# A change to a kernel

A Trainium2 kernel in raw Bass. Each change is traced through the code before it is run; then its result is given, and at the end why.

## The inputs

From the reference program:

~~~python
D_MODEL = 2048
BATCH = 1
SEQ = 256
DEPTH = 1
MIX_WIDTH = D_MODEL
POOL_WIDTH = MIX_WIDTH // 2
RWKV_WIDTH = MIX_WIDTH - POOL_WIDTH
POOL_WINDOWS = (2, 4, 8, 16)
N_POOL_GROUPS = len(POOL_WINDOWS)
POOL_GROUP = POOL_WIDTH // N_POOL_GROUPS
HEAD_SIZE = 64
N_RWKV_HEADS = RWKV_WIDTH // HEAD_SIZE
D_DECAY_LORA = 64
D_AAA_LORA = 64
D_MV_LORA = 32
D_GATE_LORA = 160
D_FF = 4 * D_MODEL
D_PLE = 256
NORM_EPS = 1e-6
GN_EPS = 64e-5
SHIFT_WIDTH = 3 * RWKV_WIDTH + D_DECAY_LORA + D_AAA_LORA + D_GATE_LORA
IN_WIDTH = POOL_WIDTH + SHIFT_WIDTH
GLA_HEADS = 4
GLA_DK = D_MODEL // 16
GLA_DV = D_MODEL // 8
GLA_GATE_RANK = 16
GLA_GATE_TAU = 16.0
GLA_CHUNK = 64
CONV_WIDTH = 4
NSA_HEADS = 8
NSA_KV_HEADS = 2
NSA_GROUP = NSA_HEADS // NSA_KV_HEADS
NSA_HEAD_DIM = 128
CMP_BLOCK = 32
CMP_STRIDE = 16
CMP_HIDDEN = 128
SEL_BLOCK = 64
SEL_TOPK = 16
WINDOW = 512
Q_BLOCK = 128
D_FF_2 = -(-8 * D_MODEL // (3 * 256)) * 256
EPS = 1e-6
NEG = -1e30
GLA_QK = GLA_HEADS * GLA_DK
def setup_inputs(seed=0):
    out = dict(first_inputs(seed))
    for name, value in second_inputs(seed + 1).items():
        if name != "x":
            out[name + "_2"] = value
    return out
def setup_inputs(seed=0):
    import zlib
    import numpy as np
    out = dict(_drawn_inputs(seed))
    spreads = {}
    factors = {'attn_norm': 3.089,
     'k_k': 6.054,
     'gn_g': 6.863,
     'gn_b': 6.575,
     'mlp_norm': 2.685,
     'ple_norm': 174.383,
     'attn_norm_g_2': 4.241,
     'gla_gate_w2_2': 3.24,
     'gla_gate_b_2': 64.0,
     'gla_norm_g_2': 6.719,
     'nsa_q_norm_g_2': 8.0,
     'nsa_kc_norm_g_2': 200.0,
     'nsa_ks_norm_g_2': 26.646,
     'nsa_kw_norm_g_2': 23.585,
     'cmp_k_pos_2': 8.0,
     'cmp_v_pos_2': 22.983,
     'ffn_norm_g_2': 12.669}
    for name, (base, spread) in spreads.items():
        noise = np.random.default_rng([zlib.crc32(name.encode()), seed]).standard_normal(out[name].shape)
        drawn = base * np.exp(spread * noise) if base else spread * noise
        out[name] = __import__('jax').numpy.asarray(drawn.astype(out[name].dtype))
    for name, factor in factors.items():
        out[name] = (out[name] * factor).astype(out[name].dtype)
    return out
~~~

## The kernel

This version passes the check below. Parts that the changes do not touch are left out, as marked.

~~~python
from contextlib import ExitStack
import numpy as np
import concourse.bass as bass
from concourse import mybir
F32 = mybir.dt.float32
ALU = mybir.AluOpType
ACT = mybir.ActivationFunctionType
AX = mybir.AxisListType.X
P = 128
T = 256
TT = T // P
D = 2048
KT = D // P
# ... lines 14 to 59 left out
    parts, at = constants(), 0
# ... lines 61 to 76 left out
SIGNALS = """
    w_used const_loaded zeroed rows_loaded norm_turned waup_loaded gup_loaded y_ready x_loaded sum_step
    out_stored w_low x_low rms_placed side_turned z_copied x1_low in_low head_sums wa_ready kk_squared head_acts
# ... lines 80 to 87 left out
    w_high x0_loaded x1_loaded n1_dve n1_act x1_high in_high wag_shifted lc_ready sd_ready gn_var gn_root
# ... lines 89 to 93 left out
def build(nc, inp, consts, out):
    ctx = ExitStack()
    places = {}
    def sbuf(name, shape, *r32_places):
        t = ctx.enter_context(nc.sbuf_tensor(name, shape, F32))
        at = nc.sbuf_base - 4 * int(np.prod(shape[1:]))
        places[name] = [(c, n, nc.alloc_sbuf_tensor_at(f"{name}_r{c}", [P, n], mybir.dt.float32r, offset=at + 4 * c))
                        for c, n in r32_places]
        return t
    def r32(ap, early=False):
        end = ap.offset + sum((n - 1) * step for step, n in list(ap.ap)[1:])
        known = places[ap.tensor.name]
        if ap.tensor.name == "arena":
            known = known[-EARLY:] if early else known[:-EARLY]
        for c, n, t in known:
            if c <= ap.offset and end < c + n:
                return bass.AP(tensor=t, offset=ap.offset - c, ap=[[n, P]] + [list(d) for d in ap.ap][1:])
    def high_of(ap, early=False):
        return r32(ap, early).bitcast(F32)
    xs = sbuf("xs", [P, TT, D])
    actT = sbuf("actT", [P, KT, T], (0, KT * T))
    ring = sbuf("ring", [P, 2, KT * CW], *((2048 * j, 2048) for j in range(8)))
# ... lines 116 to 125 stand in the diff
    R32_AT += [(SWL_AT, 56 * KT)]
    R32_AT += [(at // 8 * 8, n + 8) for at, n in ((Z_AT, 2048), (GA_AT, 2048))]
    EARLY = 2
    arena = sbuf("arena", [P, NA], *R32_AT)
    PS = ctx.enter_context(nc.psum_tensor("PS", [P, 8, 512], F32))
    S = {n: ctx.enter_context(nc.semaphore(n)) for n in SIGNALS.split()}
    def con(name):
        at, n = CONST_AT[name]
        return cst[:, at:at + n]
    def col(name, i=0):
        return pcol[:, COL[name] + i:COL[name] + i + 1]
    def split(v, dims):
        if len(dims) == 2:
            return v.rearrange("p (a b) -> p a b", a=dims[0])
        if len(dims) == 3:
            return v.rearrange("p (a b c) -> p a b c", a=dims[0], b=dims[1])
        if len(dims) == 4:
            return v.rearrange("p (a b c d) -> p a b c d", a=dims[0], b=dims[1], c=dims[2])
        return v
    def area(at, *dims):
        n = int(np.prod(dims))
        assert at + n <= NA, (at, dims)
        return split(arena[:, at:at + n], dims)
# ... lines 149 to 160 left out
    def unit_at(s, j):
        return ring[:, s, 2048 * j:2048 * (j + 1)]
    def half_at(s, q):
        return ring[:, s, 1024 * q:1024 * (q + 1)]
    def slot(s):
        return ring[:, s, :].rearrange("p (k n) -> p k n", k=KT)
    LO, HI = slice(0, C), slice(C, P)
    HALF = [LO, HI]
    ss, ms, sq, rs = (small[:, 2 * i:2 * i + 2] for i in range(4))
    gnm, gnv, gns = (small[:, 8 + 16 * i:24 + 16 * i] for i in range(3))
# ... lines 171 to 182 left out
    wag = area(AR_AT, KT, 288)
# ... lines 184 to 191 left out
    XH1, XL1 = ([unit_at(0, 2 * i + h).rearrange("p (k t) -> p k t", k=8) for h in range(2)] for i in range(2))
# ... lines 193 to 200 left out
    omu = small[:, 8:32]
# ... lines 202 to 208 left out
    bonus = zr
    Ytok = area(16 * ZW, TT, RW)
    waup = xflat[:, 0:RW]
    PW = T + 16
    ZP = xflat[:, RW:RW + HM * PW].rearrange("p (m t) -> p m t", m=HM)
    PB = [xflat[:, RW + HM * PW + i * PW:RW + HM * PW + (i + 1) * PW] for i in range(2)]
    SD = [area(SD_AT, HM, C), ring[:, 1, 0:HM * C].rearrange("p (m i) -> p m i", m=HM)]
    DIF = VM
    GT = area(B + 2048, HM, T)
    XN1 = area(B, TT, D)
    gain1 = small[:, 64:80]
    RB1 = area(AR_AT + 5632, T)
    chunk_sums = small[:, 56:64].rearrange("p (t c) -> p t c", t=TT)
    gain4 = small[:, 64:80]
    scaled_sums = small[:, 80:88].rearrange("p (t c) -> p t c", t=TT)
    rs_fin, rs_n4, rs_sq, rs_gate, rs_n5, scaled_ss = (small[:, 88 + 2 * i:90 + 2 * i] for i in range(6))
    SQ_AT = 26000
    square_out = area(SQ_AT, CW)
    diagonal = area(SQ_AT, TT, P)
    RB = con("levels")[:, 0:T]
    frow = area(25088, P)[0:16]
# ... lines 230 to 236 stand in the diff
    RQ = [area(8240 + 1024 * b, 4, T) for b in range(2)]
    pproj = area(8240, 4, 2, CW)
    ptok = area(AR_AT + 8192, TT, 256)
    pT = area(AR_AT + 8192, 2, T)
    fing = area(8240, 4, CW)
    TOK = {"n2": (HTH, HTL), "n3": (HTH, HTL), "n4": (XH, actT), "n5": (XH, HTL)}
    GC = 16 * (T + 3)
    ZG = area(0, 16, T + 3)
    LB = area(0, GH, T)
    WD = [area(1024 + 1024 * i, GH, T) for i in range(2)]
    Q1 = area(3072, GH, T)
    VTOK = area(0, TT, RW)
    KTOK = area(2048, TT, GH, GDK)
    GOQ = area(HTL_AT, 16, T)
    CV = area(GC + 4096, 16, T)
    OT = area(GC + 4096, TT, RW)
    XC = [area(10288 + 992 * i, CB, 31) for i in range(2)]
    actf = actT[:, :, :].rearrange("p k t -> p (k t)")
    gate_sb = split(actf[:, 3072:4096], (TT, CW))
    LRG, gates = area(16432, T), area(16688, TT, 24)
    LR = LRG[0:16]
    MX, SM, WT = (area(16736 + 48 * i, TT, 3, NH) for i in range(3))
    QSQ, KSQ = area(HTL_AT, 8, T), area(GC + 4096, 4, T)
# ... lines 260 to 263 left out
    SWH, SW = area(24064, KT, SWM), area(SWL_AT, KT, SWM)
# ... lines 265 to 269 left out
    GDEC = small[:, 8:8 + GH * NCH].rearrange("p (h c) -> p h c", h=GH)
# ... lines 271 to 280 left out
    PSW = [area(HIW_AT, 2, NH, P), area(XH_AT, 2, NH, T)]
# ... lines 282 to 285 left out
    HIO = [area(at, 1024) for at in (18944, 19968, HTL_AT, HTL_AT + 1024)]
# ... lines 287 to 291 left out
    def wcols(name, c0, n=CW, k0=0, nk=KT):
        return W[name].rearrange("(k p) n -> p k n", p=P)[:, k0:k0 + nk, c0:c0 + n]
    N_WAG, N_KRV, N_POOL, N_SMALL, N_OUT, N_F1, N_GATE = 0, 1, 7, 9, 10, 14, 46
    N_GLA, N_KCVC, N_KSVS, N_KWVW, N_GOQ, N_CMP, N_OUT2, N_REST2, N_F2, N_END = 50, 54, 55, 56, 57, 61, 62, 64, 66, 104
    F1_PARTS = 4
    F2_PARTS, F2_GROUPS = 3, 3
    F2_LAST = FF2 // CW - F2_PARTS * F2_GROUPS
    F2_N = 2 * F2_GROUPS + 4
    UNITS = {4: (0, 1, 2, 3), 3: (0, 1, 2), 2: (0, 2)}
    def used(n, i=None, per=2, unit=4):
        v = 4 * n + unit
        return v if i is None else i * (4 * per) + v
    def split_count(n, j, i=None, per=2):
# ... lines 305 to 307 left out
        return v if i is None else i * (4 * per) + v
# ... lines 309 to 311 left out
    def counts(units, j):
        q = units.index(j)
        return (units[q + 1] if q + 1 < len(units) else 4) - j
# ... lines 315 to 322 left out
    def _(sp):
        def load(n, dsts, srcs, i=None, per=2):
            for h in range(2):
                if n >= 2:
                    whole = n - 2 in (N_POOL, N_POOL + 1, N_SMALL)
                    sp.wait_ge(S["w_used"], used(n - 2, i, per, 4 if whole else 2 * (h + 1)))
                sp.dma_start(dsts[h], srcs[h]).then_inc(S[f"w_loaded{2 * (n % 2) + h}"], 16)
        def k_halves(n, name, c0, nc=CW, k0=0, nk=KT // 2, i=None, per=2, step=0, k_step=0):
# ... lines 331 to 340 left out
            load(n, dsts, srcs, i, per)
        def column_halves(n, name, c0, i=None, per=2, step=0):
            w = W[name].rearrange("(k p) n -> p k n", p=P)
            dsts, srcs = [], []
            for h in range(2):
                at = c0 + h * CW // 2
                dsts.append(ring[:, n % 2, 4096 * h:4096 * (h + 1)].rearrange("p (k n) -> p k n", k=KT))
                srcs.append(w[:, :, slice(at, at + CW // 2) if i is None else slice(i * step + at, i * step + at + CW // 2)])
            load(n, dsts, srcs, i, per)
# ... lines 350 to 360 left out
        for t, rows in enumerate(ROWS):
            at = 0
            for name, n in rows:
# ... lines 364 to 366 left out
                elif name == "mu_tail":
                    dst, src = prow[at:at + 1, t, 0:32], W["mu_shift"][26 * P:].unsqueeze(0)
                elif name == "r_k":
                    src = W["r_k"].rearrange("(r e) c -> r (e c)", e=2)
                elif name == "gla_conv_w_2":
# ... lines 372 to 376 left out
        def unit_load(n, j):
            if n > N_KRV:
                sp.wait_ge(S["w_used"], used(n - 1, unit=j + 1))
# ... lines 380 to 385 left out
            sp.dma_start(unit_at(1, j).rearrange("p (k n) -> p k n", k=8 if n < N_POOL else KT), src)\
# ... lines 387 to 389 left out
        sp.wait_ge(S["norm_turned"], KT // 2)
# ... lines 391 to 396 left out
        sp.wait_ge(S["w_used"], used(N_POOL + 1, unit=2))
        sp.dma_start(gup, W["g_up"][0:P]).then_inc(S["gup_loaded"], 16)
        sp.dma_start(gup2, W["g_up"][P:]).then_inc(S["gup_loaded"], 16)
        sp.wait_ge(S["w_used"], used(N_POOL + 1, unit=3))
# ... lines 401 to 403 left out
        sp.wait_ge(S["w_used"], used(N_SMALL))
        sp.dma_start(xs[:], xin).then_inc(S["x_loaded"], 16)
        for n in range(N_OUT + 1, N_F1):
            k_halves(n, "w_out", CW * (n - N_OUT))
        for i in range(F1_PARTS):
            for c in range(4):
                column_halves(N_F1 + c, "w_ffn_up", CW * c, i, 8, 4 * CW)
            for g in range(4):
                k_halves(N_F1 + 4 + g, "w_ffn_down", CW * g, i=i, per=8, k_step=KT)
        load_loop(N_GATE, 4, "w_ple_gate", 0)
        for i in range(2):
            for j in range(2):
                column_halves(N_GLA + j, "w_in_2", j * CW, i, step=2 * CW)
# ... lines 417 to 422 left out
        for n in range(N_OUT2, N_F2):
# ... lines 424 to 426 left out
        def ffn2_part(n, c0, groups, i=None):
            for m in range(groups):
                for j, name in enumerate(("w_gate_2", "w_up_2")):
                    column_halves(n + 2 * m + j, name, c0 + m * CW, i, F2_N, F2_GROUPS * CW)
            for g in range(4):
                k_halves(n + 2 * groups + g, "w_down_2", CW * g, k0=c0 // P, nk=(8, 4) if groups == 3 else 4,
                         i=i, per=F2_N, k_step=4 * F2_GROUPS)
        for i in range(F2_PARTS):
            ffn2_part(N_F2, 0, F2_GROUPS, i)
        ffn2_part(N_F2 + F2_PARTS * F2_N, F2_PARTS * F2_GROUPS * CW, F2_LAST)
# ... lines 437 to 441 left out
    def _(pe):
        def loaded(n, i=None):
            v = 16 * (n // 2 + 4)
            for h in range(2):
                pe.wait_ge(S[f"w_loaded{2 * (n % 2) + h}"], v if i is None else i * 16 + v)
        def rows_out(n, dst, m, k_tiles=KT, f0=0):
            for k in range(k_tiles):
                mm = pe.matmul(dst, slot(n % 2)[:, k, f0:f0 + m], actT[:, k, :], start=(k == 0), stop=(k == k_tiles - 1))
            return mm
        def chunk_rows(n, g, tiles=4):
            for f in range(tiles):
                mm = rows_out(n, half(g)[:, f, :], P, f0=f * P)
            return mm
        def three(dst, weights, tokens, first, last, early=False):
            (wh, wl), (xh, xl) = weights, tokens
            for q, (w, x) in enumerate(((wh, xh), (wh, xl), (wl, xh))):
                mm = pe.matmul(dst, r32(w, early), r32(x, early), start=first and q == 0, stop=last and q == 2)
            return mm
        def split_rows(n, g, tokens, i=None, per=2, fresh=None):
            xh, xl = tokens
            for j in range(4):
                pe.wait_ge(S["w_low"], split_count(n, j, i, per))
# ... lines 464 to 470 stand in the diff
                            pe.wait_ge(S["x_low"], XSPLIT[fresh] + 5 + k // 2)
                        c = slice(f * P, (f + 1) * P)
                        mm = three(pair[g][:, f, h * T:(h + 1) * T], (wh[:, k, c], wl[:, k, c]),
                                   (xh[:, k0 + k, :], xl[:, k0 + k, :]), k0 + k == 0, k0 + k == KT - 1)
                    if f:
                        mm.then_inc(S["w_used"], 1)
                    if fresh and j == 0 and f == (fresh == "n4"):
                        turn(fresh, 3)
        def turn(p, c):
            pe.wait_ge(S["sum_step"], CLOSES[p] + c + 1)
            banks = 2 if p == "n4" else 4
            for j in (2 * c, 2 * c + 1):
                if j >= banks:
                    pe.wait_ge(S["x_low"], XSPLIT[p] + j - banks + 1)
                for q in range(2):
                    for t in range(TT):
                        k = 2 * j + q
                        mm = pe.transpose(PS[:, 8 - banks + j % banks, q * T + t * P:q * T + (t + 1) * P],
                                          xs[:, t, k * P:(k + 1) * P], ident)
                mm.then_inc(S["norm_turned"], 1)
        def split_tokens(n, out, xh, xl, i=None, per=2, units=UNITS[4], ready=None, after=None):
            for q, j in enumerate(units):
# ... lines 493 to 499 stand in the diff
                        mm = three(out[:, t, :], (xh(x)[:, tok], xl(x)[:, tok]), (wh[:, k, :], wl[:, k, :]),
                                   x == 0, x == 4 * len(units) - 1)
                mm.then_inc(S["w_used"], counts(units, j))
                if after and q in after:
                    after[q]()
        def first_tokens():
            pe.wait_ge(S["const_loaded"], 32)
            pe.transpose(PS[:, 7, 0:16], arow, ident[0:16, 0:16]).then_inc(S["side_turned"], 1)
            for j in range(KT // 2):
                pe.wait_ge(S["x0_loaded" if j < 4 else "x1_loaded"], 16)
                if j == 7:
                    pe.wait_ge(S["n1_dve"], 1)
                for q in range(2):
                    for t in range(TT):
                        k = 2 * j + q
                        mm = pe.transpose(PS[:, j, q * T + t * P:q * T + (t + 1) * P], xs[:, t, k * P:(k + 1) * P], ident)
                mm.then_inc(S["norm_turned"], 1)
        def factors_over_rows(n):
            pe.wait_ge(S["rms_placed"], TT * (n + 1))
            for t in range(TT):
                mm = pe.matmul(PS[:, 4, t * P:(t + 1) * P], con("ones"), diagonal[:, t, :], start=True, stop=True)
# ... lines 521 to 523 left out
        def narrow(f, n):
            for k in range(KT):
# ... lines 526 to 530 left out
                mm = pe.matmul(half(0)[0:n, f, :], wag[:, k, f * P:f * P + n], actT[:, k, :], start=(k == 0), stop=(k == KT - 1))
# ... lines 532 to 540 left out
        def split_kr(n):
            pe.wait_ge(S["z_copied"], n)
            for j in range(4):
# ... lines 544 to 548 left out
                wh, wl = (a.rearrange("p (k n) -> p k n", k=8) for a in (high_at(u), unit_at(1, j)))
                for f in range(2):
                    for k in range(8):
                        c = slice(f * P, (f + 1) * P)
                        mm = three(pair[n % 2][:, f, h * T:(h + 1) * T], (wh[:, k, c], wl[:, k, c]),
                                   (XH1[j % 2][:, k, :], XL1[j % 2][:, k, :]), k0 + k == 0, k0 + k == KT - 1, True)
# ... lines 555 to 598 left out
        def pool_tile(q, half):
            u = 24 + q
            if half == 0:
# ... lines 602 to 604 left out
                elif q != 5:
                    pe.wait_ge(S["z_copied"], 7 + q if q < 5 else 8 + q)
            wh, wl = (a.rearrange("p (k n) -> p k n", k=KT) for a in (high_at(u), unit_at(1, q % 4)))
            for k in range(8 * half, 8 * half + 8):
                mm = three(PS[:, pool_bank(q), 0:T], (wh[:, k, :], wl[:, k, :]),
                           (XH1[half][:, k - 8 * half, :], XL1[half][:, k - 8 * half, :]), k == 0, k == KT - 1, True)
# ... lines 611 to 748 left out
        for i in range(F1_PARTS):
            if i == F1_PARTS - 1:
# ... lines 751 to 755 left out
            for c in range(4):
# ... lines 757 to 760 left out
                split_rows(N_F1 + c, c % 2, TOK["n2"], i, 8, fresh="n2" if i == c == 0 else None)
            for g in range(4):
# ... lines 763 to 766 left out
                if i == F1_PARTS - 1 and g == 1:
                    pe.wait_ge(S["side_copied"], 1)
                    pe.wait_ge(S["rs_ready"], 1)
                split_tokens(N_F1 + 4 + g, pair[g % 2], lambda k: XH[:, k, :], lambda k: actT[:, k, :], i, 8,
                             ready=(lambda q: pe.wait_ge(S["ffn1_low"], i * 4 + (q + 1))) if g == 0 else None,
                             after={0: lambda: turn("n3", g - 1)} if i == F1_PARTS - 1 and g else None)
# ... lines 773 to 782 left out
        for c in range(4):
            pe.wait_ge(S["sum_step"], SUM["gate"] + c - 1)
            split_tokens(N_GATE + c, pair[c % 2], lambda k: gh[:, k, :], lambda k: gl[:, k, :],
# ... lines 786 to 788 left out
        for c in range(4):
# ... lines 790 to 792 left out
            split_rows(N_GLA + c, c % 2, TOK["n4"], fresh="n4" if c == 0 else None)
            if c == 0:
                factors_over_rows(1)
        def half_unit(n, q):
            g, j, e = n % 2, q // 2, q % 2
            pe.wait_ge(S["w_low"], half_count(n, q))
            h, k0 = j // 2, j % 2 * 8 + 4 * e
            wh, wl = (a.rearrange("p (k n) -> p k n", k=4) for a in (HIH[q % 4], half_at(n % 2, q)))
            for f in range(2):
                c = slice(f * P, (f + 1) * P)
                for k in range(4):
                    dst, x = pair[g][:, f, h * T:(h + 1) * T], (XH[:, k0 + k, :], actT[:, k0 + k, :])
                    first, last = k0 + k == 0, k0 + k == KT - 1
                    if n in (N_KSVS, N_KWVW) and h == 1:
                        mm = three(dst, (x[0][:, c], x[1][:, c]), (wh[:, k, :], wl[:, k, :]), first, last)
                    else:
                        mm = three(dst, (wh[:, k, c], wl[:, k, c]), x, first, last)
            mm.then_inc(S["w_used" if e else "half_used"], 1)
        for n in range(N_KCVC, N_GOQ):
# ... lines 812 to 814 left out
            if n == N_KSVS:
                pe.wait_ge(S["w_low"], NARROW)
                for k in range(KT):
                    mm = three(PS[0:SWM, 4, 0:T], (SWH[:, k, :], SW[:, k, :]), (XH[:, k, :], actT[:, k, :]),
                               k == 0, k == KT - 1)
# ... lines 820 to 844 left out
        def gate_query(c, *units, between=None):
            n = N_GOQ + c
            for j in units:
# ... lines 848 to 964 left out
        def first_half(*qs):
            for q in qs:
# ... lines 967 to 969 left out
                pe.wait_ge(S["w_low"], half_count(n, q % 8))
# ... lines 971 to 974 left out
                wh, wl = (a.rearrange("p (k n) -> p k n", k=2) for a in (HIO[q % 4], half_at(n % 2, q % 8)))
                for k in range(2):
                    for t in range(TT):
                        x, tok = 2 * (q % 4) + k, slice(t * P, (t + 1) * P)
                        mm = three(first_sums[c][:, t, :], (XH2[:, x, tok], actT[:, x, tok]), (wh[:, k, :], wl[:, k, :]),
# ... lines 980 to 1020 left out
            for q, (s, kt) in enumerate(parts):
                g = g0 + q
                pe.wait_ge(S["pt_copied"], g + 1)
                if s == 2:
                    mm = pe.matmul(o, VCMP[:, kv, :], PTC[g % 4], start=False, stop=True)
                else:
                    mm = pe.matmul(o, VSW[:, s, kt, kv * DH:(kv + 1) * DH], PTR[g % 4], start=(q == 0), stop=False)
                mm.then_inc(S["pt_used"], 1)
                if q + 4 < len(parts):
                    turned(q + 4)
        pe.wait_ge(S["cs_read"], 2)
        pe.wait_ge(S["sum_step"], SUM["first2"] + 2)
        attention(0, 0, 8)
        attention(0, 1, 9)
        first_half(10, 11)
        attention(1, 0, 12)
        attention(1, 1, 13)
        first_half(14, 15)
        pe.wait_ge(S["att_out"], TT * KVH)
        for c in range(4):
            n = N_REST2 + c // 2
            if c >= 2:
# ... lines 1043 to 1049 stand in the diff
                        mm = three(pair[c % 2][:, t, :], (XH2[:, x, tok], actT[:, x, tok]), (wh[:, k, :], wl[:, k, :]),
                                   x == 8, x == KT - 1)
                mm.then_inc(S["w_used"], 1)
                if j % 2 == 0 and c:
                    turn("n5", c - 1)
        def ffn2_part(n, groups, silus, sums, i=None, per=F2_N):
            def at(v, step):
                return v if i is None else i * step + v
            units = UNITS[groups]
            for m in range(groups):
                if m == 0:
                    pe.wait_ge(S["sum_step"], at(sums - 1, 4))
                else:
                    pe.wait_ge(S["ffn2_scaled"], at(silus + m, F2_GROUPS))
                split_rows(n + 2 * m, 0, TOK["n5"], i, per, fresh="n5" if i == m == 0 else None)
                if i == m == 0:
                    factors_over_rows(2)
                if m == 0:
                    pe.wait_ge(S["sum_step"], at(sums, 4))
                else:
                    pe.wait_ge(S["ffn2_mul"], at(silus + m, F2_GROUPS))
                split_rows(n + 2 * m + 1, 1, TOK["n5"], i, per)
            for g in range(4):
# ... lines 1073 to 1076 left out
                split_tokens(n + 2 * groups + g, pair[g % 2], lambda k: HTH[:, k, :], lambda k: actT[:, k, :], i, per, units,
                             (lambda q: pe.wait_ge(S["ffn2_low"], at(silus + q + 1, F2_GROUPS))) if g == 0 else None)
        for i in range(F2_PARTS):
            ffn2_part(N_F2, F2_GROUPS, 0, SUM["ffn2"], i)
        ffn2_part(N_F2 + F2_PARTS * F2_N, F2_LAST, F2_PARTS * F2_GROUPS, SUM["ffn2"] + 4 * F2_PARTS)
    @block.scalar
    def _(act):
# ... lines 1084 to 1088 left out
        def copy(dst, src, scale=1.0):
            return act.activation(dst, src, ACT.Copy, scale=scale)
# ... lines 1091 to 1099 left out
        def scaled_squares(c):
            act.wait_ge(S["chunk_scaled"], c + 1)
            for t in range(TT):
                act.wait_ge(S["chunk_summed"], SUMMED["scaled"] - 8 + 2 * c + t)
                act.activation(square_out, xs[:, t, CW * c:CW * (c + 1)], ACT.Square,
                               accum_out=scaled_sums[:, t, c:c + 1]).then_inc(S["chunk_summed"], 1)
        def tokens_high(p, gain, c):
            banks = 2 if p == "n4" else 4
            for j in (2 * c, 2 * c + 1):
                act.wait_ge(S["norm_turned"], KT // 2 * NORMS[p] + j + 1)
                for q in range(2):
                    k = 2 * j + q
                    by = gain4[:, k:k + 1] if p == "n4" else col(gain, k)
                    ins = copy(r32(TOK[p][0][:, k, :]), PS[:, 8 - banks + j % banks, q * T:(q + 1) * T], by)
                ins.then_inc(S["x_high"], 1)
        def norm_chunk(p, gain, c):
            squares(p, c)
            tokens_high(p, gain, c)
        def high(n, js, i=None, per=2, units=UNITS[4], free=False):
            for j in js:
                if j % 2 == 0:
# ... lines 1121 to 1128 stand in the diff
        for j in range(1, KT // 2, 2):
            act.wait_ge(S["norm_turned"], j + 1)
            for q in range(2):
                k = 2 * j + q
                ins = copy(actT[:, k, :], PS[:, j, q * T:(q + 1) * T], gain1[:, k:k + 1])
            ins.then_inc(S["n1_act"], 1)
        act.activation(XN1[:, 0, :], xs[:, 0, :], ACT.Square, accum_out=ss[:, 0:1]).then_inc(S["chunk_summed"], 1)
        root("n1")
        for h in range(2):
            act.wait_ge(S["n1_dve"], 6 + h)
            copy(r32(XH1[h]), XN1[:, h, :].rearrange("p (k t) -> p k t", k=8)).then_inc(S["x1_high"], 1)
        def high1(n, *js):
            for j in js:
                u = 4 * (n - N_KRV) + j
                act.wait_ge(S[f"w_loaded{j}"], 16 * n)
                if high_free(u):
                    act.wait_ge(S["w_used"], high_free(u))
                copy(r32(high_at(u), True), unit_at(1, j)).then_inc(S["in_high"], 1)
        high1(1, 0, 1)
        act.wait_ge(S["side_turned"], 2)
        copy(pcol[:], PS[:, 5, 0:2 * P]).then_inc(S["z_copied"], 1)
        act.wait_ge(S["wag_shifted"], 1)
# ... lines 1151 to 1157 left out
        def z_out(n):
            act.wait_ge(S["w_used"], used(n))
            at = (8, 12, 0, 4, 16, 20)[n - N_KRV]
            for i in range(4):
                z, mu = pair[n % 2][:, i % 2, i // 2 * T:(i // 2 + 1) * T], col("mu_shift", at + i)
                copy(Z[:, at + i, 1:ZW], z, omu[:, at + i:at + i + 1])
                ins = copy((VM if at < 16 else tmp1)[:, (at + i) % 8, :], z, mu)
# ... lines 1165 to 1176 left out
        for m in range(HM):
            copy(kk[:, m, :], zk[:, m, :], col("k_k", m))
# ... lines 1179 to 1202 left out
        copy(kk.rearrange("p m t -> p (m t)"), banks4).then_inc(S["head_acts"], 1)
        high1(6, 3)
        high1(7, 0)
        for g in range(2 * (NCH - 1)):
            c, m0 = g // 2, g % 2 * 4
            act.wait_ge(S["bk_turned"], g + 1)
            copy(BKtok(c)[:, m0:m0 + 4, :], PS[:, 4 + g % 4, :].rearrange("p (m j) -> p m j", m=4)).then_inc(S["bk_copied"], 1)
        def pool_in(q):
            act.wait_ge(S["w_used"], used(N_POOL + q // 4, unit=q % 4 + 1))
            copy(ZP[:, q, 16:PW], PS[:, pool_bank(q), 0:T]).then_inc(S["z_copied"], 1)
# ... lines 1213 to 1217 left out
        for g in range(4):
            act.wait_ge(S["d_turned"], g + 1)
            copy(Di[:, 2 * g:2 * g + 2].rearrange("p m c j -> p (m c j)"), PS[:, INV[g], :]).then_inc(S["d_ready"], 1)
        def place_v(c):
            act.wait_ge(S["v_turned"], c + 1)
            for e in range(2):
                h = HALF[1 - e]
                ins = copy(UV(c)[h, :, e, :], PS[h, 4 + c, :].rearrange("p (m i) -> p m i", m=HM))
# ... lines 1226 to 1231 left out
        for e in range(2):
            copy(G[HALF[e], :, e, :, 0:C], AR[HALF[e], :, :, 0:C]).then_inc(S["at_placed"], 1)
# ... lines 1234 to 1240 left out
        def mixer_high(q):
            copy(r32(XH[:, 4 * q:4 * q + 4, :]), actT[:, 4 * q:4 * q + 4, :]).then_inc(S["mixed_high"], 1)
        def pool_scaled(h):
            act.wait_ge(S["w_used"], used(N_SMALL, unit=1 + 3 * h))
            for m in range(4 * h, 4 * h + 4):
                copy(actT[:, m, :], PS[:, m // 2, m % 2 * T:(m % 2 + 1) * T], col("pool_scale", m)).then_inc(S["pool_out"], 1)
            act.wait_ge(S["pool_out"], 4 * h + 4)
            mixer_high(h)
        def gate_out(h):
            act.wait_ge(S["w_used"], used(N_SMALL, unit=2 + h))
            copy(GT[:, 4 * h:4 * h + 4, :].rearrange("p m t -> p (m t)"), banks4[:, 1024 * h:1024 * (h + 1)])\
                .then_inc(S["gate_copied"], 1)
        for c in range(NCH):
            act.wait_ge(S["u_ready"], c + 1)
            copy(UV(c)[LO, :, 0, :], PS[LO, 1, :].rearrange("p (m i) -> p m i", m=HM)).then_inc(S["u_placed0"], 1)
            if c < 3:
                pool_in(5 + c)
            if c < NCH - 1:
                act.wait_ge(S["sd_ready"], c + 1)
                copy(UV(c + 1)[LO, :, 0, :], SD[(c + 1) % 2][LO]).then_inc(S["s_placed0"], 1)
# ... lines 1261 to 1264 left out
            elif c == 2:
                group_root(0)
            if c % 2:
                t = c // 2
                act.wait_ge(S["y_ready"], c + 1)
                copy(Ytok[:, t, :].rearrange("p (m e i) -> p e m i", m=HM, e=2),
# ... lines 1271 to 1287 left out
        for i in range(F1_PARTS):
            for c in range(8):
                n = N_F1 + c
# ... lines 1291 to 1294 left out
                if i == F1_PARTS - 1:
                    if c == 0:
                        act.wait_ge(S["side_turned"], 3)
                        copy(pT.rearrange("p k t -> p (k t)"), PS[:, 4, :]).then_inc(S["side_copied"], 1)
# ... lines 1299 to 1301 left out
                if c < 4:
                    act.wait_ge(S["w_used"], used(n, i, 8))
                    act.activation(by_half(RQ[c % 2]), out_rows(c % 2), ACT.Relu).then_inc(S["ffn1_relu"], 1)
        for c in range(4):
            n = N_GATE + c
# ... lines 1307 to 1313 left out
            act.wait_ge(S["w_used"], used(n))
# ... lines 1315 to 1319 left out
        def high_half(n, *qs):
            for q in qs:
                if q % 4 == 0:
                    act.wait_ge(S[f"w_loaded{2 * (n % 2) + q // 4}"], 16 * (n // 2 + 4))
                if n == N_KCVC and q < 4:
                    act.wait_ge(S["w_used"], used(n - 1, unit=q // 2 + 1))
                elif q % 2:
# ... lines 1327 to 1329 left out
                copy(r32(HIH[q % 4]), half_at(n % 2, q)).then_inc(S["w_high"], 1)
        for c in range(4):
            n = N_GLA + c
# ... lines 1333 to 1343 left out
        def values_out(n):
            act.wait_ge(S["groups_read"], 10 + n - N_KSVS)
            for t in range(TT):
                ins = copy(VSW[:, n - N_KSVS, t], pair[n % 2][:, t, T:2 * T], rs_n4[:, t:t + 1])
# ... lines 1348 to 1356 left out
        act.wait_ge(S["w_used"], used(N_GLA + 3))
        copy(r32(SWH), SW).then_inc(S["w_high"], 1)
# ... lines 1359 to 1399 left out
        def v_copy(t):
            act.wait_ge(S["gv_turned"], t + 1)
            copy(VTOK[:, t, :], PS[:, 4 + 2 * t:6 + 2 * t, :].rearrange("p b n -> p (b n)")).then_inc(S["gkv_copied"], 1)
        def o_copy(t):
            act.wait_ge(S["go_ready"], 2 * t + 2)
            copy(OT[:, t, :], PS[:, 4:6, :].rearrange("p b n -> p (b n)")).then_inc(S["o_copied"], 1)
        act.wait_ge(S["gk_turned"], 1)
        copy(KTOK.rearrange("p t h d -> p (t h d)"), PS[:, 6:8, :].rearrange("p b n -> p (b n)")).then_inc(S["gkv_copied"], 1)
# ... lines 1408 to 1412 left out
        for i in range(2):
            copy(XC[i][:, :, 30:31], PS[:, 2, i * CB:(i + 1) * CB].unsqueeze(2)).then_inc(S["side_copied"], 1)
        act.wait_ge(S["nk_ready"], 2)
        o_copy(0)
        def o_root(t):
            act.wait_ge(S["gn_var"], TT + t + 1)
            act.activation(small[:, 32:36], small[:, 28:32], ACT.Sqrt).then_inc(S["gn_root"], 1)
        def high_first(*qs):
            for q in qs:
# ... lines 1422 to 1424 left out
                if q < 2:
                    act.wait_ge(S["w_used"], used(N_GOQ + 3))
                elif q < 4:
                    act.wait_ge(S["on_read"], 4)
                elif q % 2:
# ... lines 1430 to 1432 left out
                copy(r32(HIO[q % 4]), half_at(n % 2, q % 8)).then_inc(S["w_high"], 1)
# ... lines 1434 to 1440 left out
        def attention_high(t, kv):
            k = 8 + kv * GRP
            copy(r32(XH2[:, k:k + GRP, t * P:(t + 1) * P]), PS[:, kv, :].rearrange("p (h t) -> p h t", h=GRP))\
# ... lines 1444 to 1450 left out
        for i in range(4):
            act.wait_ge(S["on_read"], i + 1)
            copy(r32(XH2[:, 2 * i:2 * i + 2, :]), actT[:, 2 * i:2 * i + 2, :]).then_inc(S["gla_high"], 1)
        act.wait_ge(S["w_used"], used(N_CMP))
        for i in range(2):
            link(copy(HB[i][:, 0:1], PS[:, 3, i * 31 + 30:i * 31 + 31]))
# ... lines 1457 to 1462 left out
        copy(VCMP.rearrange("p v d -> p (v d)"), PS[0:NB, 3, P:P + KVH * DH]).then_inc(S["side_copied"], 1)
# ... lines 1464 to 1480 left out
        for kv in range(KVH):
            for s, kt in [(s, kt) for s in range(2) for kt in range(TT)] + [(2, 0)]:
                act.wait_ge(S["pt_ready"], g + 1)
                act.wait_ge(S["pt_used"], g - 3)
                if s == 2:
                    ins = copy(PTC[g % 4], PS[0:NB, PT_BANKS[g % 4], :])
                else:
                    ins = copy(PTR[g % 4], PS[:, PT_BANKS[g % 4], :])
# ... lines 1489 to 1495 left out
        act.wait_ge(S["w_used"], used(N_OUT2 + 1, unit=3))
        high(N_REST2, (1, 2, 3), free=True)
        for c in range(4):
# ... lines 1499 to 1502 left out
            elif c == 2:
                high(N_F2, (0, 1))
        high(N_F2, (2,))
        def ffn2_part(n0, groups, i=None, last=False):
            plan = [UNITS[4]] * (2 * groups) + [UNITS[groups]] * 4 + [UNITS[4]]
            for c, (units, after) in enumerate(zip(plan, plan[1:])):
                n = n0 + c
                high(n, units[-1:], i, F2_N, units)
# ... lines 1511 to 1513 left out
                if not (last and c == len(plan) - 2):
                    high(n + 1, after[:-1], i, F2_N, after)
# ... lines 1516 to 1518 left out
        for i in range(F2_PARTS):
            ffn2_part(N_F2, F2_GROUPS, i)
        ffn2_part(N_F2 + F2_PARTS * F2_N, F2_LAST, last=True)
    @block.vector
    def _(v):
# ... lines 1524 to 1537 left out
            for t in range(TT):
                v.tensor_scalar(diagonal[:, t, :], ident, factors[:, t:t + 1], None, ALU.mult).then_inc(S["rms_placed"], 1)
        def copy_rows(n, rows=RB):
            v.wait_ge(S["rb_turned"], n)
            link(v.tensor_copy(rows, PS[:, 4, 0:T]))
        def times_rows(dst, src, rows=RB):
            by = rows[0:dst.shape[0]]
            for n in reversed(dst.shape[1:-1]):
                by = by.unsqueeze(1).broadcast_to([by.shape[0], n] + list(by.shape[1:]))
            return v.tensor_tensor(dst, src, by, ALU.mult)
        def tokens_low(p, gain, c):
            banks = 2 if p == "n4" else 4
            th, tl = TOK[p]
            for j in (2 * c, 2 * c + 1):
                v.wait_ge(S["x_high"], XSPLIT[p] + j + 1)
                for q in range(2):
                    k = 2 * j + q
                    by = gain4[:, k:k + 1] if p == "n4" else col(gain, k)
                    ins = v.scalar_tensor_tensor(r32(tl[:, k, :]), PS[:, 8 - banks + j % banks, q * T:(q + 1) * T], by,
                                                 high_of(th[:, k, :]), ALU.mult, ALU.subtract)
                ins.then_inc(S["x_low"], 1)
        def low(n, js, i=None, per=2, units=UNITS[4]):
# ... lines 1560 to 1566 stand in the diff
                ins = v.tensor_tensor(xs[:, :, at], pair[g], xs[:, :, at], ALU.add)
            else:
                for t in range(TT):
                    ins = v.scalar_tensor_tensor(xs[:, t, at], pair[g][:, t], by[:, t:t + 1], xs[:, t, at], ALU.mult, ALU.add)
            ins.then_inc(S["sum_step"], 1)
        def columns(c):
            return slice(CW * c, CW * (c + 1))
        v.wait_ge(S["side_turned"], 1)
        v.tensor_copy(gain1, PS[:, 7, 0:16]).then_inc(S["n1_dve"], 1)
        v.wait_ge(S["n1_dve"], 1)
        for j in range(0, KT // 2, 2):
            v.wait_ge(S["norm_turned"], j + 1)
            for q in range(2):
                k = 2 * j + q
                ins = v.tensor_scalar(actT[:, k, :], PS[:, j, q * T:(q + 1) * T], gain1[:, k:k + 1], None, ALU.mult)
            ins.then_inc(S["n1_dve"], 1)
        link(v.tensor_tensor_reduce(out=XN1[:, 1, :], in0=xs[:, 1, :], in1=xs[:, 1, :], scale=1.0, scalar=0.0,
                                    op0=ALU.mult, op1=ALU.add, accum_out=ss[:, 1:2]))
        v.wait_ge(S["chunk_summed"], SUMMED["n1"])
        link(root("n1", v.tensor_scalar(ms, ss, 1.0 / D, EPS, ALU.mult, ALU.add), rs))
        place_diagonal(rs)
        copy_rows(1, RB1)
# ... lines 1589 to 1592 left out
        def low1(n, *js):
            for j in js:
                u = 4 * (n - N_KRV) + j
                v.wait_ge(S["in_high"], u + 1)
                w = unit_at(1, j)
                v.tensor_tensor(r32(w), w, high_of(high_at(u), True), ALU.subtract).then_inc(S["in_low"], 1)
        for h in range(2):
            v.wait_ge(S["x1_high"], h + 1)
            v.tensor_tensor(r32(XL1[h]), XN1[:, h, :].rearrange("p (k t) -> p k t", k=8), high_of(XH1[h]), ALU.subtract)\
# ... lines 1602 to 1605 left out
        v.wait_ge(S["w_used"], used(N_WAG))
# ... lines 1607 to 1611 left out
        v.tensor_tensor(DIF[:, 0:2, :], Z[:, 24:26, 0:T], Z[:, 24:26, 1:ZW], ALU.subtract)
        link(v.tensor_tensor(DIF[0:32, 2, :], Z[0:32, 26, 0:T], Z[0:32, 26, 1:ZW], ALU.subtract))
# ... lines 1614 to 1654 left out
        for m in range(HM):
            ins = v.tensor_scalar(tmp1[:, m, :], ga[:, m, :], 1.0, col("k_a", m), ALU.subtract, ALU.mult)
# ... lines 1657 to 1706 left out
        for lv in range(len(LEVELS)):
# ... lines 1708 to 1719 left out
            elif lv in (1, 3):
# ... lines 1721 to 1725 left out
        def group_squares(t):
# ... lines 1727 to 1730 left out
            link(v.tensor_tensor(y, y, along(gnm, C), ALU.subtract))
# ... lines 1732 to 1740 left out
        for c in range(NCH):
# ... lines 1742 to 1747 left out
            elif c == 2:
# ... lines 1749 to 1763 left out
        def mixer_low(q):
            v.wait_ge(S["mixed_high"], q + 1)
            x = actT[:, 4 * q:4 * q + 4, :]
            v.tensor_tensor(r32(x), x, high_of(XH[:, 4 * q:4 * q + 4, :]), ALU.subtract).then_inc(S["sum_step"], 1)
# ... lines 1768 to 1784 left out
        for c in range(4):
# ... lines 1786 to 1789 left out
            add_out(used(N_OUT + c), c % 2, columns(c))
        for i in range(F1_PARTS):
            for c in range(8):
                n = N_F1 + c
# ... lines 1794 to 1798 left out
                if i == F1_PARTS - 1:
                    if c == 4:
                        v.wait_ge(S["side_turned"], 3)
                        g4 = COL["attn_norm_g_2"]
                        v.tensor_tensor(gain4, PS[:, 5, 0:16], pcol[:, g4:g4 + KT], ALU.mult).then_inc(S["rs_ready"], 1)
                    if c > 4:
                        tokens_low("n3", "ple_norm", c - 5)
                if 1 <= c <= 4:
                    v.wait_ge(S["ffn1_high"], i * 4 + c)
                    tiles = slice(4 * (c - 1), 4 * c)
                    v.tensor_tensor(r32(actT[:, tiles]), RQ[(c - 1) % 2], high_of(XH[:, tiles]), ALU.subtract).then_inc(S["ffn1_low"], 1)
                low(n + 1, (0, 1, 2), i, 8)
                if c >= 4:
                    add_out(used(n, i, 8), c % 2, columns(c - 4), rs_sq)
        def scale_residual(c):
            v.wait_ge(S["fing_loaded"], 16)
            v.wait_ge(S["norm_turned"], KT // 2 * NORMS["n4"] + 2 * c + 2)
# ... lines 1816 to 1818 left out
        for c in range(4):
            n, r = N_GATE + c, xs[:, :, columns(c)]
# ... lines 1821 to 1831 left out
        def low_half(n, *qs):
            for q in qs:
                v.wait_ge(S["w_high"], half_count(n, q))
                u = half_at(n % 2, q)
                v.tensor_tensor(r32(u), u, high_of(HIH[q % 4]), ALU.subtract).then_inc(S["w_low"], 1)
# ... lines 1837 to 1847 left out
        def group_out(c):
            n = N_GLA + c
            v.wait_ge(S["w_used"], used(n))
# ... lines 1851 to 1853 left out
        for c in range(4):
            n = N_GLA + c
# ... lines 1856 to 1872 left out
            elif c < 3:
# ... lines 1874 to 1880 left out
        def keys_out(n):
            v.wait_ge(S["w_used"], used(n))
# ... lines 1883 to 1890 left out
        def level_diffs(*levels):
            for n in levels:
# ... lines 1893 to 1895 left out
                v.tensor_tensor(halves(WD[n % 2], w, 0), ref, first, ALU.subtract)
                v.tensor_tensor(halves(WD[n % 2], w, 1), halves(LB, w, 1), ref, ALU.subtract).then_inc(S["level_diff"], 1)
# ... lines 1898 to 1915 left out
        def gate_query(c):
            v.wait_ge(S["w_used"], used(N_GOQ + c))
# ... lines 1918 to 1934 left out
        v.wait_ge(S["w_high"], NARROW)
        v.tensor_tensor(r32(SW), SW, high_of(SWH), ALU.subtract).then_inc(S["w_low"], 1)
# ... lines 1937 to 1953 left out
        link(v.scalar_tensor_tensor(LB, LB, 0.0, Q1, ALU.min, ALU.subtract))
# ... lines 1955 to 1958 left out
        v.tensor_tensor(K4.rearrange("p h (c j) -> p (h c) j", c=NCH), along(lbf[:, :, C - 1], C), lbf, ALU.subtract)\
# ... lines 1960 to 2019 left out
        om, ov, osq = small[:, 24:28], small[:, 28:32], small[:, 32:36]
        oj = area(XH_AT + 2048, GH, GDV)
        def low_first(*qs):
            for q in qs:
                n = N_OUT2 + q // 8
                v.wait_ge(S["w_high"], half_count(n, q % 8))
                u = half_at(n % 2, q % 8)
                v.tensor_tensor(r32(u), u, high_of(HIO[q % 4]), ALU.subtract).then_inc(S["w_low"], 1)
# ... lines 2028 to 2080 left out
        def attention_low(t, kv):
            v.wait_ge(S["att_high"], t * KVH + kv + 1)
            k = 8 + kv * GRP
            v.tensor_tensor(r32(actT[:, k:k + GRP, t * P:(t + 1) * P]), PS[:, kv, :].rearrange("p (h t) -> p h t", h=GRP),
                            high_of(XH2[:, k:k + GRP, t * P:(t + 1) * P]), ALU.subtract).then_inc(S["att_out"], 1)
# ... lines 2086 to 2096 left out
        def mixed_low(i):
            v.wait_ge(S["gla_high"], i + 1)
            x = slice(2 * i, 2 * i + 2)
            v.tensor_tensor(r32(actT[:, x, :]), actT[:, x, :], high_of(XH2[:, x, :]), ALU.subtract).then_inc(S["gla_low"], 1)
# ... lines 2101 to 2159 left out
        for c in range(4):
# ... lines 2161 to 2164 left out
            elif c == 2:
                low(N_F2, (0, 1))
            add_out(4 * N_REST2 + 2 * c + 2, c % 2, columns(c))
        low(N_F2, (2,))
        def ffn2_part(n0, groups, muls, i=None, last=False):
# ... lines 2170 to 2172 left out
            for c, (units, after) in enumerate(zip(plan, plan[1:])):
                n = n0 + c
                low(n, units[-1:], i, F2_N, units)
# ... lines 2176 to 2179 left out
                if c % 2 == 0 and 2 <= c <= 2 * groups:
# ... lines 2181 to 2183 left out
                    v.tensor_tensor(r32(actT[:, tiles]), RQ[1], high_of(HTH[:, tiles]), ALU.subtract).then_inc(S["ffn2_low"], 1)
                if not (last and c == len(plan) - 2):
                    low(n + 1, after[:-1], i, F2_N, after)
                if c < 2 * groups and c % 2 == 0:
                    if i == c == 0:
                        copy_rows(3)
                    v.wait_ge(S["w_used"], used(n, i, F2_N))
                    times_rows(by_half(RQ[0]), out_rows(0)).then_inc(S["ffn2_scaled"], 1)
                elif c < 2 * groups:
                    v.wait_ge(S["w_used"], used(n, i, F2_N))
                    v.wait_ge(S["ffn2_silu"], at(muls + c // 2 + 1))
                    v.tensor_tensor(by_half(RQ[1]), out_rows(1), by_half(RQ[0]), ALU.mult).then_inc(S["ffn2_mul"], 1)
                elif c >= 2 * groups:
                    g = c - 2 * groups
                    add_out(used(n, i, F2_N), g % 2, columns(g), rs_n5)
        for i in range(F2_PARTS):
            ffn2_part(N_F2, F2_GROUPS, 0, i)
        ffn2_part(N_F2 + F2_PARTS * F2_N, F2_LAST, F2_PARTS * F2_GROUPS, last=True)
    @block.gpsimd
    def _(pool):
# ... lines 2204 to 2211 left out
        pool.wait_ge(S["w_used"], used(N_KRV + 3))
# ... lines 2213 to 2223 left out
        for m in range(HM):
# ... lines 2225 to 2233 left out
            link(pool.tensor_tensor(ZP[:, m, 16:PW], src[:, 16:PW], ZP[:, m, 16:PW], ALU.subtract))
# ... lines 2235 to 2238 left out
        for i in range(F1_PARTS):
            for c in range(4):
                pool.wait_ge(S["ffn1_relu"], i * 4 + (c + 1))
                r = RQ[c % 2]
                pool.tensor_tensor(r32(XH[:, 4 * c:4 * c + 4]), r, r, ALU.mult)
                pool.tensor_tensor(r, r, r, ALU.mult).then_inc(S["ffn1_high"], 1)
        pool.wait_ge(S["ffn1_low"], 4 * F1_PARTS)
# ... lines 2246 to 2253 left out
        pool.wait_ge(S["w_used"], used(N_GLA - 1))
# ... lines 2255 to 2278 left out
        for i in range(F2_PARTS):
            for m in range(F2_GROUPS):
                pool.wait_ge(S["ffn2_mul"], i * F2_GROUPS + (m + 1))
                pool.tensor_tensor(r32(HTH[:, 4 * m:4 * m + 4]), RQ[1], one, ALU.mult).then_inc(S["ffn2_high"], 1)
        for m in range(F2_LAST):
            pool.wait_ge(S["ffn2_mul"], F2_PARTS * F2_GROUPS + m + 1)
            pool.tensor_tensor(r32(HTH[:, 4 * m:4 * m + 4]), RQ[1], one, ALU.mult).then_inc(S["ffn2_high"], 1)
# ... lines 2286 to 2307 left out
~~~

## The check

Each version is built for the chip and then run in the instruction-level simulator with its race detector on. The run must end, and the outputs must be finite and agree with the reference within bounds. A version can fail by a data race, a semaphore race, a deadlock, NaN or inf, wrong values, a read of memory that it has not written, or a refusal by the build. The simulator fills memory that was never written with NaN and refuses most reads of bytes that still belong to an earlier tile. The race detector takes semaphore waits and drains, with what follows from them, as order. Queue order serves between TensorE's matmuls and transposes, except in the row-tile case below; on another engine it does not order a compute instruction's write after an earlier compute instruction's read, whatever the distance. It also counts as data races, when nothing orders them, two engines on one PSUM bank and 32-partition quadrant, reads included; two matmuls from different row tiles of one tiling mode into one bank and quadrant; and two Pool instructions in which different Q7 cores both read or both write the same 16 partitions, the cores being counted from each operand's start partition. A wait on an engine's compute instruction covers its earlier compute instructions. Most reads of SBUF or PSUM bytes last written under another tensor's name are refused, padding included.

## Change 1, to the kernel above

~~~diff
--- before.py
+++ after.py
@@ -116,10 +116,11 @@
     GLAMASK_AT = CONST_AT["glamask"][0]
     cst = sbuf("cst", [P, GLAMASK_AT])
     pcol = sbuf("pcol", [P, 2 * P])
-    small = sbuf("small", [P, 104])
+    small = sbuf("small", [P, 132])
     NA = 26560
     HIW_AT, XH_AT, HTH_AT, HTL_AT = 16896, 12336, 0, 4144
-    R32_AT = [(HIW_AT + 2048 * j, 2048) for j in range(4)] + [(at, KT * T) for at in (XH_AT, HTH_AT, HTL_AT)]
+    WIDE_AT = 16448
+    R32_AT = [(WIDE_AT, 8640)] + [(at, KT * T) for at in (XH_AT, HTH_AT, HTL_AT)]
     Z_AT = 16 * (T + 1)
     GA_AT, A_AT = 27 * (T + 1) + 3 * 2048, 27 * (T + 1) + 5 * 2048
     SWL_AT = 25088
@@ -230,7 +231,16 @@
     arow = frow
     gup, gup2 = ring[:, 1, 2048:3072], ring[0:32, 1, 3072:4096]
     poolw = ring[:, 1, 4096:6144].rearrange("p (q n) -> p q n", q=8)
-    HIW = [area(HIW_AT + 2048 * j, 2048) for j in range(4)]
+    def high_home(n, i, j):
+        if N_F1 <= n < N_GATE:
+            part = ((i or 0) + (n - N_F1) // 8) % F1_PARTS
+        elif n >= N_F2:
+            part = (i or 0) + (n - N_F2) // F2_N
+        elif N_GATE <= n < N_GLA:
+            part = 0
+        else:
+            return area(HIW_AT + 2048 * j, 2048)
+        return area(WIDE_AT + 2112 * j + 16 * part, 2048)
     HIH = [area(HIW_AT + 1024 * j, 1024) for j in range(4)]
     XH = area(XH_AT, KT, T)
     HTH, HTL = area(HTH_AT, KT, T), area(HTL_AT, KT, T)
@@ -464,7 +474,7 @@
                 h, k0 = j // 2, j % 2 * 8
                 if fresh and j < 2:
                     pe.wait_ge(S["x_low"], XSPLIT[fresh] + 4 + 2 * j)
-                wh, wl = (a.rearrange("p (k n) -> p k n", k=8) for a in (HIW[j], unit_at(n % 2, j)))
+                wh, wl = (a.rearrange("p (k n) -> p k n", k=8) for a in (high_home(n, i, j), unit_at(n % 2, j)))
                 for f in range(2):
                     for k in range(8):
                         if fresh and j == 1 and f == 0 and k in (4, 6):
@@ -493,7 +503,7 @@
                 pe.wait_ge(S["w_low"], split_count(n, j, i, per))
                 if ready is not None:
                     ready(q)
-                wh, wl = (a.rearrange("p (k n) -> p k n", k=4) for a in (HIW[j], unit_at(n % 2, j)))
+                wh, wl = (a.rearrange("p (k n) -> p k n", k=4) for a in (high_home(n, i, j), unit_at(n % 2, j)))
                 for k in range(4):
                     for t in range(TT):
                         x, tok = 4 * q + k, slice(t * P, (t + 1) * P)
@@ -1043,7 +1053,7 @@
                 pe.wait_ge(S["sum_step"], SUM["out2"] + c - 1)
             for j in (2 * (c % 2), 2 * (c % 2) + 1):
                 pe.wait_ge(S["w_low"], split_count(n, j))
-                wh, wl = (a.rearrange("p (k n) -> p k n", k=4) for a in (HIW[j], unit_at(n % 2, j)))
+                wh, wl = (a.rearrange("p (k n) -> p k n", k=4) for a in (high_home(n, i, j), unit_at(n % 2, j)))
                 for k in range(4):
                     for t in range(TT):
                         x, tok = 8 + j % 2 * 4 + k, slice(t * P, (t + 1) * P)
@@ -1121,8 +1131,8 @@
                     v = 16 * (n // 2 + 4)
                     act.wait_ge(S[f"w_loaded{2 * (n % 2) + j // 2}"], v if i is None else i * (8 * per) + v)
                 if not free:
-                    act.wait_ge(S["w_used"], used(n - 1, i, per, j + 1))
-                copy(r32(HIW[j]), unit_at(n % 2, j)).then_inc(S["w_high"], counts(units, j))
+                    act.wait_ge(S["w_used"], used(n - 1, i, per, min(j + 2, 4) if n == N_GLA else j + 1))
+                copy(r32(high_home(n, i, j)), unit_at(n % 2, j)).then_inc(S["w_high"], counts(units, j))
         act.dma_start(cst[:, 0:2 * P], consts[:, 0:2 * P]).then_inc(S["const_loaded"], 16)
         act.dma_start(arow, W["attn_norm"].rearrange("(r c) -> r c", c=P)).then_inc(S["const_loaded"], 16)
         act.wait_ge(S["n1_dve"], 1)
@@ -1560,7 +1570,7 @@
             for j in js:
                 v.wait_ge(S["w_high"], split_count(n, j, i, per) + (counts(units, j) - 1))
                 u = unit_at(n % 2, j)
-                v.tensor_tensor(r32(u), u, high_of(HIW[j]), ALU.subtract).then_inc(S["w_low"], counts(units, j))
+                v.tensor_tensor(r32(u), u, high_of(high_home(n, i, j)), ALU.subtract).then_inc(S["w_low"], counts(units, j))
         def add_out(w, g, at, by=None):
             v.wait_ge(S["w_used"], w)
             if by is None:
~~~

### Trace

1. The hunks, in order.
- H1: `small` grows from 104 to 132 columns; `WIDE_AT = 16448`; the four float32r places at `HIW_AT + 2048 * j` become one place `(WIDE_AT, 8640)`, arena columns 16448..25088.
- H2: list `HIW` becomes `high_home(n, i, j)`.
- H3, H4, H5: TensorE's `wh` in `split_rows`, `split_tokens` and the `N_REST2` loop.
- H6: ScalarE `high`: destination, and a larger `w_used` wait for `n == N_GLA`.
- H7: VectorE `low`: second input.

2. H1. `small` gains 112 bytes per partition, and `NA` is unchanged. The SBUF total cannot be formed from the printed lines. The merged place ends at 16448 + 8640 = 25088, as the old fourth place did (16896 + 8192). `r32` takes the first place containing the operand, so `HIH`, `HIO` (18944, 19968) and `SWH` (24064) all resolve to `arena_r16448`. The XH place covers 12336..16432 and does not overlap it. The `EARLY` entries stay last. The definition of `high_at` is left out.

3. The homes. Old unit j is 16896 + 2048j: 16896, 18944, 20992, 23040, ending at 25088. Wide unit j of part p starts at 16448 + 2112j + 16p.
- p = 0: 16448..18496, 18560..20608, 20672..22720, 22784..24832.
- p = 3: 16496..18544, 18608..20656, 20720..22768, 22832..24880.
The gap between units is 64 columns and the largest shift 48, so wide unit j overlaps only wide unit j for any two parts. All lie inside the place and inside `NA`.

4. Do writer and readers agree on `part`? For F1, TensorE passes `N_F1 + c, i`, so part = i. ScalarE and VectorE use `n + 1` with the same i: n = 21 gives 22, part (i + 1) % 4. TensorE then reads n = 14 at i + 1, the same home. For i = 3 the result is part 0 and TensorE reads `N_GATE` at part 0, which matches. For F2, `F2_N` = 10: n0 = 66, i = 0, last c = 9, n + 1 = 76 gives part 1, and TensorE's (66, 1) gives 1. At i = 2, 76 gives 3, and the last part n = 96..103 with i None gives 3. In H5, n is 64 or 65, which takes the `else` branch, so the stale loop variable `i` has no effect on the address. The addresses are consistent.

5. Wide to wide. `high` waits `used(n - 1, i, per, j + 1)`, meaning TensorE is done with unit j of the previous weight. By step 3 that is the only overlap, and TensorE's read followed `w_low`, so VectorE's read is covered too. For `UNITS[3]` and `UNITS[2]`, `counts` fills the skipped values, and matmuls complete in program order, as the Trainium skill's page "TensorE: Matmul & The Clock Gate" states. These transitions close.

6. Old to wide at n = 14. Wide unit 0 (16448..18496) overlaps old 0 only. Wide 1 (18560..20608) overlaps old 0 and 1; wide 2 overlaps old 1 and 2; wide 3 (22784..24832) overlaps old 2 and 3. The wait for j + 1 units covers all units up to j, so the copy is ordered after those reads.

7. Wide to old at n = 50. Old 0 (16896..18944) overlaps wide 0 and wide 1 (from 18560); old 1 overlaps wide 1 and 2; old 2 overlaps wide 2 and 3; old 3 overlaps wide 3. H6 waits for 2, 3, 4, 4 units of n = 49: `used(49, unit=2)` = 198, then 199, 200, 200. That is sufficient. Can it deadlock? Unit 1 of 49 needs `w_low` for it, which needs its `high`. The counted order of `w_high` puts all of 49 before 50, so TensorE can reach 200 without 50. Other waits in the gate loop are left out.

8. Old to wide at n = 66. `high(N_F2, (0, 1))` waits 4·65 + 1 and 4·65 + 2, and `(2,)` waits 4·65 + 3. The geometry is that of step 6. The `HIO` halves of 62 and 63 were read by earlier matmuls. This closes for the weights.

9. New bytes: columns 16448..16896, which the old homes never touched. Who else lives there? `LRG` 16432..16688, `gates` 16688..16736, and `MX, SM, WT` 16736..16880. All are attention-phase buffers between n = 50 and n = 64, when `high_home` returns old homes. The writes: the last wide unit 0 before them is n = 49. Their first writes follow TensorE work of n ≥ 50 (the narrow product at `N_KSVS` into `PS[0:SWM, 4]`); the lines themselves are left out. The next wide write is at n = 66, unit 0, 16448..18496. It waits `w_used` ≥ 261, an increment in the `N_REST2` loop after `pe.wait_ge(S["att_out"], TT * KVH)`. `att_out` comes from VectorE's `attention_low`, so VectorE's earlier reads of `gates`, `MX`, `SM`, `WT` are covered, and ScalarE's through `att_high`. That write is ordered.

10. The same range at n = 14. Layer one has `Ytok` at 16·257 = 4112..6160 and `XN1`, `GT` at offsets from `B`, whose value is left out. `GA_AT` = 6939 + 6144 = 13083, ending 15131. `A_AT` = 6939 + 10240 = 17179, so the 2048 columns before it, 15131..17179, cover the new range. High of n = 14 waits `used(13, unit=1)`, the last `w_out` chunk, which needs the mixed output of the whole RWKV part. Readers of that buffer precede it on the chain through `mixed_high` and `sum_step`. During 46..49 the buffers `pproj`, `fing` (8240..) lie elsewhere. `ptok` and `pT` sit at `AR_AT + 8192` and are live during F1's last part; `AR_AT` is not printed. With `RB1` at `AR_AT + 5632` and `SQ_AT` = 26000, a value near `A_AT` puts them about 25371..25883, above all homes; the printed lines do not fix it.

11. Reads under another name. Each wide unit is written whole by `copy(r32(high_home(...)))` before `high_of` and `three` read it, under `arena_r16448`. Reads under the name `arena` of 16448..16896 must follow a fresh write under `arena`. `LR = LRG[0:16]` and `gates` are written in the attention phase after n = 49. Whether any relies on an earlier write, such as a memset, is left out. The homes' offsets remain multiples of 64 bytes, legal as before for each engine.

12. Weighing. No printed line shows a fault. The addresses agree across three engines, and the one transition that needs a longer wait receives it. The riskiest new access is the copy into old unit 0 at n = 50, overlapping wide unit 1, closed by `min(j + 2, 4) if n == N_GLA`. Remaining uncertainty lies in unprinted users of 16448..16896, in unprinted uses of `HIW`, and in SBUF space. The forecast is a pass.

Verdict before the run: it passes the check (chance of passing: 70 in 100).

### Result

The version passed the check. It also gave the right result on a Trainium2 chip.

## Why change 1 passed

A near version read memory that it had not written, or went out of bounds:

~~~text
RuntimeError: Attempt to read data for sbuf tensor arena_r16896_58 (id: 22) accessed memory that's potentially conflicting with
  - arena_r16448_62 (line 100, 
~~~

From that version to this one:

~~~diff
--- before.py
+++ after.py
@@ -121,5 +121,5 @@
     HIW_AT, XH_AT, HTH_AT, HTL_AT = 16896, 12336, 0, 4144
     WIDE_AT = 16448
-    R32_AT = [(HIW_AT + 2048 * j, 2048) for j in range(4)] + [(WIDE_AT + 2112 * j, 2112) for j in range(4)] + [(at, KT * T) for at in (XH_AT, HTH_AT, HTL_AT)]
+    R32_AT = [(WIDE_AT, 8640)] + [(at, KT * T) for at in (XH_AT, HTH_AT, HTL_AT)]
     Z_AT = 16 * (T + 1)
     GA_AT, A_AT = 27 * (T + 1) + 3 * 2048, 27 * (T + 1) + 5 * 2048
@@ -233,9 +233,9 @@
     poolw = ring[:, 1, 4096:6144].rearrange("p (q n) -> p q n", q=8)
     def high_home(n, i, j):
-        if n < 0:
-            part = (i or 0) + (n - N_F1) // 8
+        if N_F1 <= n < N_GATE:
+            part = ((i or 0) + (n - N_F1) // 8) % F1_PARTS
         elif n >= N_F2:
             part = (i or 0) + (n - N_F2) // F2_N
-        elif n<0:
+        elif N_GATE <= n < N_GLA:
             part = 0
         else:
~~~

The weakest place is how `r32` names an operand: it returns the first place in `R32_AT` that contains it. ScalarE writes a whole unit, `copy(r32(high_home(n, i, j)), …)`, while `three` calls `r32` on slices such as `wh[:, k, c]`. The check refuses most reads of bytes last written under another tensor's name, these matmuls' reads included, so the unit and its slices must resolve to one place. `R32_AT = [(WIDE_AT, 8640)]` ensures that: it stands first and covers 16448..25088, which holds every old and wide home.

The near version listed the four `HIW_AT + 2048 * j` places ahead of the four `WIDE_AT + 2112 * j` places, and used wide homes only for `n >= N_F2`. At n = 66, unit 0 (16448..18496) fits only `arena_r16448` and is written under that name. In `split_rows` with f = 0, slices k = 0 and 1 (16448..16576, 16704..16832) keep it. Slice k = 2 (16960..17088) fits the earlier place `arena_r16896`. Both names match the message; it names no instruction, so this matmul is the likely reader. The bytes addressed are the same under either name, so by the code that refusal concerns names (near version on a chip: not run).

The ordering risk, old unit j over wide unit j + 1 at `N_GLA`, is closed by `min(j + 2, 4)`.

The trace in hindsight. The forecast was right. Steps 2 and 11 decided it: one place, `arena_r16448`, names writer and readers alike. Neither step noticed that TensorE resolves slices rather than whole units, which is why the single place is needed. Step 12 ranked the `N_GLA` wait as riskiest; no run tests its removal.

Steps 2 (`high_at`), 7, 9 and 11 rested partly on left-out lines, and step 10 guessed `AR_AT` near `A_AT`. The pass settles the open doubts: SBUF space suffices, no use of `HIW` remains, and no unprinted user of 16448..16896 conflicts.

To carry over. When a change moves buffers among aliased views that a helper picks by first fit on address, resolve the name for the writer's whole operand and separately for the readers' smallest slices. Overlapping places can give the two different names.
